# A change to a kernel

A Trainium2 kernel in raw Bass. Each change is traced through the code before it is run; then its result is given, and at the end why.

## The inputs

From the reference program:

~~~python
D_MODEL = 1024
BATCH = 1
SEQ = 512
DEPTH = 2
CONV_WIDTH = 3
HEAD_DIM = 64
N_HEADS = D_MODEL // HEAD_DIM
N_KV_GROUPS = 4
HEADS_PER_GROUP = N_HEADS // N_KV_GROUPS
N_BRANCH = 3
N_KV_SLOTS = 2 * N_BRANCH
CMP_BLOCK = 32
CMP_STRIDE = 16
CMP_HIDDEN = 256
SLC_BLOCK = 64
N_SELECT = 16
WINDOW = 512
Q_BLOCK = 128
FORCE_BONUS = 1000.0
ROPE_THETA = 10000.0
N_GROUPS = 4
EXPERTS_PER_GROUP = 8
N_EXPERTS = N_GROUPS * EXPERTS_PER_GROUP
TOP_K_INNER = 2
D_EXPERT = D_MODEL // 2
DISPATCH_ROWS = 256
RMS_EPS = 1e-6
kernel_name = 'hybrid_shortconv_nsa_hmoe'
_drawn_inputs = setup_inputs
def setup_inputs(seed: int = 0) -> dict:
    key = jax.random.key(seed)
    ks = iter(jax.random.split(key, 32))
    f32 = jnp.float32
    def nrm(shape, scale):
        return jax.random.normal(next(ks), shape, f32) * scale
    d = D_MODEL
    n_a = DEPTH // 2
    n_b = DEPTH - n_a
    gd = N_KV_GROUPS * HEAD_DIM
    qd = N_HEADS * HEAD_DIM
    cin = CMP_BLOCK * HEAD_DIM
    return {
        'x': nrm((BATCH, SEQ, d), 1.0),
        'positions': jnp.tile(jnp.arange(SEQ, dtype=jnp.int32)[None, :], (BATCH, 1)),
        'norm_mix': 1.0 + nrm((DEPTH, d), 0.02),
        'norm_ffn': 1.0 + nrm((DEPTH, d), 0.02),
        'conv_w_in': nrm((n_a, d, 3 * d), d ** -0.5),
        'conv_w': nrm((n_a, CONV_WIDTH, d), CONV_WIDTH ** -0.5),
        'conv_w_out': nrm((n_a, d, d), d ** -0.5),
        'norm_kv': 1.0 + nrm((d,), 0.02),
        'w_kv': nrm((d, N_KV_SLOTS * gd), d ** -0.5),
        'cmp_pos_k': nrm((CMP_BLOCK, HEAD_DIM), 0.1),
        'cmp_w1_k': nrm((cin, CMP_HIDDEN), cin ** -0.5),
        'cmp_w2_k': nrm((CMP_HIDDEN, HEAD_DIM), CMP_HIDDEN ** -0.5),
        'cmp_pos_v': nrm((CMP_BLOCK, HEAD_DIM), 0.1),
        'cmp_w1_v': nrm((cin, CMP_HIDDEN), cin ** -0.5),
        'cmp_w2_v': nrm((CMP_HIDDEN, HEAD_DIM), CMP_HIDDEN ** -0.5),
        'attn_w_in': nrm((n_b, d, qd + N_BRANCH * N_HEADS), d ** -0.5),
        'attn_w_out': nrm((n_b, qd, d), qd ** -0.5),
        'router_group_w': nrm((DEPTH, d, N_GROUPS), d ** -0.5),
        'router_group_b': nrm((DEPTH, N_GROUPS), 0.01),
        'router_expert_w': nrm((DEPTH, d, N_EXPERTS), d ** -0.5),
        'router_expert_b': nrm((DEPTH, N_EXPERTS), 0.01),
        'expert_w_gate': nrm((DEPTH, N_EXPERTS, d, D_EXPERT), d ** -0.5),
        'expert_w_up': nrm((DEPTH, N_EXPERTS, d, D_EXPERT), d ** -0.5),
        'expert_w_down': nrm((DEPTH, N_EXPERTS, D_EXPERT, d), D_EXPERT ** -0.5),
        'norm_final': 1.0 + nrm((d,), 0.02),
    }
def setup_inputs(seed=0):
    import zlib
    import numpy as np
    out = dict(_drawn_inputs(seed))
    spreads = {}
    factors = {'norm_kv': 6.137,
     'cmp_pos_k': 6.974,
     'router_group_b': 24.514,
     'norm_final': 8.478,
     'cmp_pos_v': 6.065}
    for name, (base, spread) in spreads.items():
        noise = np.random.default_rng([zlib.crc32(name.encode()), seed]).standard_normal(out[name].shape)
        drawn = base * np.exp(spread * noise) if base else spread * noise
        out[name] = __import__('jax').numpy.asarray(drawn.astype(out[name].dtype))
    for name, factor in factors.items():
        out[name] = (out[name] * factor).astype(out[name].dtype)
    return out
~~~

## The kernel

This version passes the check below. Parts that the changes do not touch are left out, as marked.

~~~python
import math
from contextlib import ExitStack
import concourse.bass as bass
from concourse import mybir
ALU = mybir.AluOpType
ACT = mybir.ActivationFunctionType
AX = mybir.AxisListType
F32 = mybir.dt.float32
F32R = mybir.dt.float32r
BF16 = mybir.dt.bfloat16
I32 = mybir.dt.int32
U32 = mybir.dt.uint32
P = 128
S = 512
D = 1024
NT = S // P
NK = D // P
EPS = 1e-6
NEG = -1e30
HD = 64
NH = 16
NG = 4
HPG = NH // NG
NBR = 3
CMP = 32
STRIDE = 16
NCMP = (S - CMP) // STRIDE + 1
NBLK = 32
HID = 256
NJ = CMP // 2
# ... lines 31 to 35 left out
G = 4
EPG = 8
E = G * EPG
F = D // 2
KF = F // P
C = 64
N_OVF = 2 * S // C
# ... lines 43 to 51 stand in the diff
HK = NK // 2
NCH = E + N_OVF
NTK = 2 * NT
class Chain:
    def __init__(self, eng, sem, base=0):
        self.eng, self.sem, self.n, self.base = eng, sem, 0, base
    def step(self, ins):
        self.n += 1
        ins.then_inc(self.sem, 1)
        self.eng.wait_ge(self.sem, self.base + self.n)
class Mem:
    pass
def program(nc, a, out):
    with ExitStack() as ctx:
        m = Mem()
        m.a, m.out = a, out
        def sb(name, shape, dt=F32):
            return ctx.enter_context(nc.sbuf_tensor(name, shape, dt))
        def sem(name):
            return ctx.enter_context(nc.semaphore(name))
# ... lines 72 to 75 left out
        m.sem = stage_sem
# ... lines 77 to 80 left out
        m.before = sb("before", [P, P], BF16)
        m.ones = sb("ones", [P, P], BF16)
        m.iota = sb("iota", [P, S])
        m.ss = sb("ss", [P, 9])
        m.rstd = sb("rstd", [P, 6, NT])
# ... lines 86 to 91 left out
        m.banks = ctx.enter_context(nc.psum_tensor("ps", [P, 8, 512], F32))
        m.ps = [m.banks[:, i, :] for i in range(8)]
        m.rows_x = [nc.dram_tensor(f"rows_x{L}", (S, D), F32, kind="Internal").ap() for L in range(2)]
# ... lines 95 to 98 left out
        m.kT, m.v, m.qr, m.spare = overlay(
            nc, "left", ("a_kT", [P, 2, NG, S], F32), ("a_v", [P, 2, NT, 2, NG, HD], F32),
            ("a_qr", [P, NK, S], F32), ("a_spare", [P, 4 * PIECE], F32))
        m.v = m.v[:, 0]
        with ExitStack() as layer:
# ... lines 104 to 111 stand in the diff
            moe_memory(nc, m, 1, layer)
            with ExitStack() as stage:
# ... lines 114 to 125 stand in the diff
def overlay(nc, side, *specs):
    with ExitStack() as ctx:
        return [ctx.enter_context(nc.sbuf_tensor(name, shape, dt, side=side)) for name, shape, dt in specs]
# ... lines 129 to 136 left out
    m.coded = m.sem("code_set")
# ... lines 138 to 166 left out
class Norm:
    def __init__(self, m, name, n):
        self.m, self.n = m, n
        self.sq, self.ms, self.rt = m.sem(name + "_squares"), m.sem(name + "_mean"), m.sem(name + "_root")
        self.own, self.xn = m.sem(name + "_own"), m.sem(name + "_normed")
        self.tr = m.sem(name + "_transposed")
        self.steps = None
    def scalar_tile(self, act, t, junk):
        m = self.m
        act.activation(junk, m.x[:, t, :], ACT.Square, accum_out=m.ss[:, t:t + 1]).then_inc(self.sq, 1)
        act.wait_ge(self.ms, t + 1)
        act.activation(m.rstd[:, self.n, t:t + 1], m.ss[:, 4 + t:5 + t], ACT.Sqrt, scale=-2.0).then_inc(self.rt, 1)
    def vector_mean(self, dve, t):
        m = self.m
        dve.wait_ge(self.sq, t + 1)
        dve.tensor_scalar(m.ss[:, 4 + t:5 + t], m.ss[:, t:t + 1], -0.5 / D, -0.5 * EPS, ALU.mult, ALU.add).then_inc(self.ms, 1)
    def vector_root(self, dve, t):
        m = self.m
        self.steps = self.steps or Chain(dve, self.own)
        own, ms, rs, tmp = self.steps, m.ss[:, 4 + t:5 + t], m.rstd[:, self.n, t:t + 1], m.ss[:, 8:9]
        dve.wait_ge(self.rt, t + 1)
        own.step(dve.reciprocal(rs, rs))
        own.step(dve.scalar_tensor_tensor(out=tmp, in0=rs, scalar=rs, in1=ms, op0=ALU.mult, op1=ALU.mult))
        own.step(dve.scalar_tensor_tensor(out=rs, in0=tmp, scalar=1.5, in1=rs, op0=ALU.add, op1=ALU.mult))
# ... lines 191 to 200 stand in the diff
                    tr.then_inc(self.tr, 1)
def conv_mixer(nc, m, r, hT, u, csb, y):
    a = m.a
    CW = 256
    NCH = D // CW
    with ExitStack() as ctx:
        def sb(name, shape, dt=F32):
            return ctx.enter_context(nc.sbuf_tensor(name, shape, dt))
        gated = sb("c_gated", [P, NK, S])
        gain = sb("c_gain", [P, NK])
# ... lines 211 to 213 left out
        xn = gated.rearrange("p k s -> p (k s)").rearrange("p (t d) -> p t d", t=NT)
        nrm = Norm(m, "c", 0)
        s_gain, s_cw, s_wout = m.sem("c_gain_in"), m.sem("c_cw_in"), m.sem("c_wout_in")
# ... lines 217 to 223 left out
        def _(sp):
            with nc.allow_non_contiguous_dma(reason="small vectors"):
                sp.dma_start(gain[:], a["norm_mix"][0].rearrange("(p k) -> p k", k=NK)).then_inc(s_gain, 16)
                sp.dma_start(cw[:], a["conv_w"][0].rearrange("w (j p) -> p w j", p=P)).then_inc(s_cw, 16)
# ... lines 228 to 232 left out
            sp.dma_start(wout[:], a["conv_w_out"][0].rearrange("(j p) n -> p j n", p=P)).then_inc(s_wout, 16)
# ... lines 234 to 240 stand in the diff
            act.activation(m.rstd[:, 4, 0:1], m.part[:], ACT.Sqrt)
# ... lines 242 to 245 left out
            for k in range(0, NK, 2):
                act.wait_ge(nrm.tr, k + 1)
# ... lines 248 to 288 left out
        def _(pe):
            nrm.tensor(pe, xn)
            for j in range(NK):
# ... lines 292 to 294 left out
                for i, c in enumerate((1, 2, 0)):
# ... lines 296 to 302 left out
                    mm.then_inc(s_proj, 1)
# ... lines 304 to 306 left out
PIECES = (("expert_w_gate", 0), ("expert_w_up", 0), ("expert_w_gate", 1), ("expert_w_up", 1),
# ... lines 308 to 313 stand in the diff
    rows = "e (h p k) n -> h e p (k n)" if name == "expert_w_down" else "e (p h k) n -> h e p (k n)"
    w = m.a[name][L].rearrange(rows, p=P, h=2)[half]
    w = w[e] if isinstance(e, int) else w[bass.ds(e, 1)].rearrange("e p n -> (e p) n")
    sp.dma_start(ring(m, L, p), w).then_inc(m.load[L][p % NR], 16)
def prefetch(sp, m, L, pieces):
    for p in pieces:
        load_piece(sp, m, L, p, p // NPIECE)
def by_k(x):
    return x.rearrange("p (q k) -> p k q", k=NK)
def by_k_out(x):
    return x.rearrange("p (k q) -> p k q", k=NK)
# ... lines 325 to 358 stand in the diff
        self.far = sb(tmp, "far", [P, NCH])
        self.both = sb(tmp, "both", [P, NT, E], BF16)
        self.t4 = sb(tmp, "t4", [P, 2, G])
        self.c1 = sb(tmp, "c1", [P, 4])
        self.one, self.base = sb(tmp, "one", [P, E]), sb(tmp, "base", [P, 2, E])
        self.ovn, self.begin = sb(tmp, "ovn", [P, E]), sb(tmp, "begin", [P, E])
        self.nsum = sb(tmp, "nsum", [P, 1])
        self.s_o, self.s_res = sem("out"), sem("res")
        self.s_sq, self.s_ms, self.s_rt, self.s_xn = sem("squares"), sem("mean"), sem("root"), sem("normed")
        self.s_tr, self.s_ev = [sem("turned_low"), sem("turned_high")], [sem("hT_act"), sem("hT_dve")]
        self.s_wg = sem("weights_scaled")
        self.s_lg, self.s_one, self.s_rank, self.s_slots = sem("logits"), sem("onehot"), sem("ranks"), sem("slots_ready")
# ... lines 371 to 387 stand in the diff
        for t in range(NT):
            if t == NT - 1:
# ... lines 390 to 396 stand in the diff
            pe.wait_ge(self.s_res, 2 * t + h + 1)
            pe.wait_ge(self.s_ev[h], t)
            for k in range(4 * h, 4 * h + 4):
                tr = pe.transpose(m.ps[4 + h][:, k % 4 * P:(k % 4 + 1) * P], m.x[:, t, k * P:(k + 1) * P], m.ident[:])
            tr.then_inc(self.s_tr[h], 1)
# ... lines 402 to 443 left out
    def tensor_table(self, pe, bank, rows, cols, halves):
        for i in range(NTK):
            for u in range(halves):
                mm = pe.matmul(bank[u * C:(u + 1) * C, 0:NCH], rows[:, i, :], cols[:, i, :],
                               start=(i == 0), stop=(i == NTK - 1))
        return mm
    def scalar(self, act):
# ... lines 451 to 457 stand in the diff
            act.wait_ge(self.s_tr[0], t + 1)
            if t >= 2:
# ... lines 460 to 468 stand in the diff
    def first_rows(self, pool):
# ... lines 470 to 479 stand in the diff
                                bounds_check=S - 1, oob_is_err=False).then_inc(self.s_rows[q % 2], 16)
    def vector(self, dve):
        m = self.m
        own = Chain(dve, self.s_own)
# ... lines 484 to 487 left out
        def root(t):
            ms, rs, tmp = m.ss[:, 4 + t:5 + t], m.rstd[:, self.n, t:t + 1], self.nsum[:]
            dve.wait_ge(self.s_sq, t + 1)
            dve.tensor_scalar(ms, m.ss[:, t:t + 1], -0.5 / D, -0.5 * EPS, ALU.mult, ALU.add).then_inc(self.s_ms, 1)
# ... lines 492 to 504 stand in the diff
                dve.wait_ge(self.s_lg, t - 1)
            dve.tensor_copy(self.hT[:, t % 2, 4:8, :].rearrange("p k q -> p (k q)"), m.ps[5][:]).then_inc(self.s_ev[1], 1)
        def first_max(vals, n, top, scratch):
            own.step(dve.tensor_reduce(top, vals, AX.X, ALU.max))
            own.step(dve.scalar_tensor_tensor(out=scratch, in0=vals, scalar=top, in1=self.falling[:, 0:n],
                                              op0=ALU.is_equal, op1=ALU.mult))
# ... lines 511 to 542 stand in the diff
            rank = m.ps[7][:, 0:NT * E].rearrange("p (t e) -> p t e", t=NT)
            cnt = m.ps[7][:, NT * E:(NT + 1) * E]
            ovn, begin = self.ovn[:], self.begin[:]
            def each(x):
                return x.unsqueeze(1).broadcast_to([P, NT, E])
            dve.tensor_tensor(self.w[:, 0, :], self.top[:, 1, :], self.top[:, 0, :], ALU.subtract).then_inc(self.s_ge, 1)
# ... lines 549 to 552 left out
            own.step(dve.tensor_tensor_scan(self.inc[:], self.one[:], ovn, 0.0, ALU.mult, ALU.add))
# ... lines 554 to 567 stand in the diff
            col, row = self.pos[:, 0], self.pos[:, 1]
            own.step(dve.tensor_scalar(col, slot, 0.5 - C / 2, MAGIC * C, ALU.add, ALU.add))
            own.step(dve.tensor_scalar(col, col, MAGIC * C, None, ALU.subtract))
            own.step(dve.tensor_tensor(row, slot, col, ALU.subtract))
            dve.tensor_tensor(self.chot[:], self.col[:].unsqueeze(1).broadcast_to([P, NTK, NCH]),
                              col.unsqueeze(2).broadcast_to([P, NTK, NCH]), ALU.is_equal).then_inc(self.s_own, 1)
# ... lines 574 to 588 left out
        for t in range(NT):
# ... lines 590 to 594 left out
            add(t, 1)
# ... lines 596 to 602 stand in the diff
        slots()
# ... lines 604 to 606 left out
        own = Chain(dve, self.s_own2)
# ... lines 608 to 622 left out
def may_wait(eng, s, v):
    if not isinstance(v, int) or v > 0:
        eng.wait_ge(s, v)
def experts(nc, m, L, r):
    with ExitStack() as ctx:
        def sb(name, shape, dt=F32):
# ... lines 629 to 634 stand in the diff
        hid, sg = sg_hid[0:C, :], sg_hid[C:P, :]
        hT = sb("hT", [P, KF, C])
# ... lines 637 to 643 stand in the diff
        s_ht, s_hev = sem("h_transposed"), sem("h_evicted")
        s_wt, s_wtab = sem("weight_table"), sem("weight_table_copied")
        s_yhi, s_ylo, s_pick = sem("y_high"), sem("y_low"), sem("picked")
# ... lines 647 to 658 stand in the diff
            return c % PAIR if c < E else PAIR
        def pe_turn(pe, n):
            q, h = n // 2, n % 2
            pe.wait_ge(r.s_rows[q % 2], 16 * (q // 2 + 1))
            wait(pe, s_xev, n)
# ... lines 664 to 682 left out
        def pe_transpose(pe, c):
            wait(pe, s_hid, c + 1)
            wait(pe, s_hev, c)
            for i in range(KF):
                h, kk = i // 2, i % 2
                tr = pe.transpose(ps_h[:, i * C:(i + 1) * C], hid[:, h * (F // 2) + kk:(h + 1) * (F // 2):2],
                                  m.ident[0:C, 0:C])
# ... lines 690 to 709 stand in the diff
                        half, last = slice(n * C, (n + 1) * C), c == chunks[-1] and part is ylo
                        mm = pe.matmul(banks[n][:], pick[half, pick_place(c), t * P:(t + 1) * P],
# ... lines 712 to 722 stand in the diff
            if PAIR <= c < E:
                for t in (2 * (c % 2), 2 * (c % 2) + 1):
                    pe_tile(pe, (PAIR * q, PAIR * q + 1), t, 4 * q + t)
            if c == 0:
                pe.wait_ge(r.s_cw, 1)
                r.tensor_table(pe, ps_c[0][0], r.rhot[:].bitcast(F32), r.cwts[:], 2).then_inc(s_wt, 1)
# ... lines 729 to 736 left out
        def act_step(act, c):
            wait(act, s_used, c * NPIECE + 4)
            wait(act, s_hid, c)
            act.activation(sg, ps_gu[C:2 * C, :], ACT.Silu).then_inc(s_sg, 1)
            wait(act, s_used, c * NPIECE + 6)
            if c == 0:
                act.wait_ge(s_wtab, 1)
            if 4 <= c < E:
# ... lines 745 to 751 stand in the diff
                pool.wait_ge(s_xt, 2 * q - 2)
                r.gather(pool, q)
        def dve_pick(dve, c):
            if PAIR <= c < E:
                dve.wait_ge(s_comb, 8 * (c // PAIR))
            if c > E:
                dve.wait_ge(s_comb, 2 * LAST + 8 * (c - E))
            dve.tensor_scalar(pick[:, pick_place(c), :], m.iota[:], r.tok[:, c:c + 1], None, ALU.is_equal
                              ).then_inc(s_pick, 1)
        def dve_turned(dve, n):
# ... lines 762 to 781 stand in the diff
            wait(dve, s_sg, c + 1)
            wait(dve, s_ht, c)
            dve.tensor_tensor(hid, sg, ps_gu[0:C, :], ALU.mult).then_inc(s_hid, 1)
            if c == 0:
                dve.wait_ge(s_wt, 1)
                dve.tensor_copy(wtab[:], ps_c[0][0][:, 0:NCH]).then_inc(s_wtab, 1)
                dve.wait_ge(s_wtab, 1)
            q, t = c // PAIR - 1, 2 * (c % 2)
            if PAIR <= c < E:
                dve_add(dve, t, 4 * q + t)
            wait(dve, s_ht, c + 1)
            wait(dve, s_used, c * NPIECE)
            dve.tensor_copy(hT[:].rearrange("p k c -> p (k c)"), ps_h[:, 0:KF * C]).then_inc(s_hev, 1)
            if c + PAIR < NCH:
                dve_turned(dve, c + PAIR)
            if PAIR <= c < E:
                dve_add(dve, t + 1, 4 * q + t + 1)
            if c < E and c % PAIR:
                for i in (c - 1, c):
                    dve_pick(dve, i)
            if c >= E:
                dve_pick(dve, c)
                dve_low(dve, c)
                for t in range(NT):
                    dve_add(dve, t, LAST + 4 * (c - E) + t)
        def overflow(eng, step):
            eng.wait_ge(r.s_table, 1)
            n = eng.value_load(m.novf[0:1, 0:1], min_val=0, max_val=N_OVF)
            with eng.If(0 < n):
                with ExitStack() as nest:
                    for j in range(N_OVF):
                        if j:
                            nest.enter_context(eng.If(j < n))
                        step(E + j)
                eng.nop()
        block = ctx.enter_context(nc.Block())
        @block.sync
        def _(sp):
            def step(c):
                e = c
                if c >= E:
                    e = sp.value_load(m.ovf_e[0:1, c - E + 1:c - E + 2], min_val=0, max_val=E - 1)
                for p in range(NPIECE * c, NPIECE * (c + 1)):
                    if p >= NR:
# ... lines 826 to 837 stand in the diff
                with nc.allow_non_contiguous_dma(reason="small vectors"):
# ... lines 839 to 854 left out
        def _(act):
# ... lines 856 to 858 left out
            act.activation(m.rstd[:, 5, 0:1], m.part[:], ACT.Sqrt)
            for t in range(NT):
                act.wait_ge(s_sum, 2 * t + 2)
# ... lines 862 to 867 stand in the diff
        @block.vector
# ... lines 869 to 875 stand in the diff
                width = D if t < NT - 1 else 512
                for c in range(0, D, width):
# ... lines 878 to 884 left out
            for n in range(PAIR):
# ... lines 886 to 893 stand in the diff
                    nrm.vector_mean(dve, t - 1)
# ... lines 895 to 902 left out
        def _(pe):
# ... lines 904 to 908 left out
            pe.wait_ge(s_add, 2 * LAST)
            for t in range(NT):
# ... lines 911 to 916 stand in the diff
    return m.raw[:, 0:2, :].rearrange("p b (k n) -> p b k n", k=NK)
# ... lines 918 to 923 left out
def shared_kv(nc, m, ctx):
    a = m.a
    NF = 4 + 4 + 8
    NB = NG * NCMP
    def keep(name, shape, dt=F32):
# ... lines 929 to 932 left out
    with ExitStack() as tmp:
        def sb(name, shape, dt=F32):
            return tmp.enter_context(nc.sbuf_tensor("b_" + name, shape, dt))
# ... lines 936 to 942 stand in the diff
        wv = m.raw[:, 4:6, :].rearrange("p b (k n) -> p b k n", k=NK)
        gain, pos, freq = m.kv_scale, sb("pos", [P, 2, NJ]), sb("freq", [P, 1])
        wg, w2 = sb("wg", [P, NK, NH * NBR]), sb("w2", [P, 2, 2, HD])
        rope, posi = sb("rope", [P, 2, S]), sb("posi", [P, S], I32)
        raw, prod = sb("rawk", [P, 2, S]), sb("prod", [P, 2, 2, S])
# ... lines 948 to 952 left out
        hid, t1 = (cv_flat[:, i * S:(i + 1) * S].rearrange("p (i n) -> p i n", i=2) for i in range(2))
# ... lines 954 to 960 stand in the diff
# ... lines 961 to 965 left out
        s_two, s_blk, s_mask, s_zero = m.sem("b_two"), m.sem("b_blocks"), m.sem("b_masks"), m.sem("b_zeroed")
        s_gate, s_g, s_ge = m.sem("b_gate_products"), m.sem("b_gate"), m.sem("b_gate_exp")
        s_hid, s_hs, s_th, s_gelu = m.sem("z_hidden"), m.sem("z_hid_sb"), m.sem("z_tanh"), m.sem("z_gelu")
        s_tr, s_hT, s_out, s_kc = m.sem("z_tr"), m.sem("z_hT"), m.sem("z_out"), m.sem("z_kc")
# ... lines 970 to 1002 left out
        def _(pool):
# ... lines 1004 to 1010 left out
            for t in range(NT):
                pool.affine_select(out=cmask[:, t, :], in_=cmask[:, t, :], compare_op=ALU.is_ge, fill=NEG,
                                   base=t * P - (CMP - 1), pattern=[[-STRIDE, NBLK]],
                                   channel_multiplier=1).then_inc(s_mask, 1)
        @block.scalar
# ... lines 1016 to 1022 stand in the diff
                act.wait_ge(s_feat, i + 1)
                act.activation(cvT[:, i // 2, i % 2, :], m.ps[FB[i % 3]][:], ACT.Copy).then_inc(s_raw, 1)
# ... lines 1025 to 1087 left out
        def _(dve):
            own = Chain(dve, s_own)
# ... lines 1090 to 1096 stand in the diff
                dve.wait_ge(s_pos, 16 * 5)
# ... lines 1098 to 1257 left out
            for t in range(NT):
# ... lines 1259 to 1265 stand in the diff
                if i >= 3:
# ... lines 1267 to 1394 left out
def attention(nc, m, r):
    a = m.a
    with ExitStack() as ctx:
        def sb(name, shape, dt=F32):
            return ctx.enter_context(nc.sbuf_tensor("t_" + name, shape, dt))
        oT = m.q
        wout = m.raw[:, 2:6, :].rearrange("p q (j n) -> p (q j) n", n=D)
        NB = 4
# ... lines 1403 to 1406 left out
        TB, OB = (4, 5), (6, 7)
# ... lines 1408 to 1413 left out
        before = [sum(t + 1 for t, g, b in steps[:i]) for i in range(len(steps) + 1)]
# ... lines 1415 to 1418 left out
        def wait_moved(eng, n):
            eng.wait_ge(s_prT[mover[n]], mover[:n + 1].count(mover[n]))
# ... lines 1421 to 1424 left out
        def _(sp):
            sp.dma_start(wout[:], a["attn_w_out"][0].rearrange("(j p) n -> p j n", p=P)).then_inc(s_wo, 16)
# ... lines 1427 to 1433 stand in the diff
            r.first_rows(pool)
# ... lines 1435 to 1554 left out
    half = HD // 2
# ... lines 1556 to 1562 left out
~~~

## The check

Each version is built for the chip and then run in the instruction-level simulator with its race detector on. The run must end, and the outputs must be finite and agree with the reference within bounds. A version can fail by a data race, a semaphore race, a deadlock, NaN or inf, wrong values, a read of memory that it has not written, or a refusal by the build. The simulator fills memory that was never written with NaN and refuses most reads of bytes that still belong to an earlier tile. The race detector takes semaphore waits and drains, with what follows from them, as order. Queue order serves between TensorE's matmuls and transposes, except in the row-tile case below; on another engine it does not order a compute instruction's write after an earlier compute instruction's read, whatever the distance. It also counts as data races, when nothing orders them, two engines on one PSUM bank and 32-partition quadrant, reads included; two matmuls from different row tiles of one tiling mode into one bank and quadrant; and two Pool instructions in which different Q7 cores both read or both write the same 16 partitions, the cores being counted from each operand's start partition. A wait on an engine's compute instruction covers its earlier compute instructions. Most reads of SBUF or PSUM bytes last written under another tensor's name are refused, padding included.

## Change 1, to the kernel above

~~~diff
--- before.py
+++ after.py
@@ -43,9 +43,10 @@
 FAR = 4096.0
 NPIECE = 6
 PIECE = 2048
-NR = 16
-ORDER = ((0, 1, 2, 3, 4, 5, 6, 7, 12, 13, 14, 15, 8, 9, 10, 11),
-         (0, 1, 6, 7, 12, 13, 14, 15, 2, 3, 4, 5, 8, 9, 10, 11))
+NR0 = 16
+NR = 17
+ORDER = ((0, 1, 2, 3, 4, 5, 6, 7, 12, 13, 14, 15, 8, 9, 10, 11, 16),
+         (0, 1, 6, 7, 12, 13, 14, 15, 2, 3, 4, 5, 8, 9, 10, 11, 16))
 NL = G + E
 PAIR = 2
 GS = PAIR * C
@@ -104,8 +105,9 @@
             moe_memory(nc, m, 0, layer)
             with ExitStack() as stage:
                 r = Router(nc, m, 0, layer, stage)
-                conv_mixer(nc, m, r, *right(nc, stage, ("c_hT", [P, NK, S], F32), ("c_u", [P, 2, S + 2], F32)),
-                           *[r.rows[:, i, :].rearrange("p (b s) -> p b s", b=2) for i in range(2)])
+                c = right(nc, stage, ("c_hT", [P, NK, S], F32), ("c_u", [P, 2, S + 2], F32))
+                r.work(c[0][:].rearrange("p k s -> p (k s)"))
+                conv_mixer(nc, m, r, *c, *[r.rows[:, i, :].rearrange("p (b s) -> p b s", b=2) for i in range(2)])
             experts(nc, m, 0, r)
         recycle_semaphores(nc, m)
         with ExitStack() as layer:
@@ -114,12 +116,12 @@
                 shared_kv(nc, m, stage)
                 m.prT, = overlay(nc, "right", ("t_prT", [P, 4, NT, S], F32))
                 r = Router(nc, m, 1, layer, stage)
-                right(nc, stage, ("t_prT_rest", [P, 3840], F32))
+                r.work(right(nc, stage, ("r1_work", [P, NK * S], F32))[0][:])
                 attention(nc, m, r)
             experts(nc, m, 1, r)
 def moe_memory(nc, m, L, ctx):
     m.load[L] = [m.sem(f"load{L}_{q}") for q in range(NR)]
-    m.raw2 = ctx.enter_context(nc.sbuf_tensor(f"raw2_{L}", [P, NR - NPIECE, PIECE], F32))
+    m.raw2 = ctx.enter_context(nc.sbuf_tensor(f"raw2_{L}", [P, NR0 - NPIECE, PIECE], F32))
     m.slot = ctx.enter_context(nc.sbuf_tensor(f"m{L}_slot", [P, NT, 2], F32))
 def right(nc, ctx, *specs):
     return [ctx.enter_context(nc.sbuf_tensor(name, shape, dt, side="right")) for name, shape, dt in specs]
@@ -191,10 +193,9 @@
     def vector_normed(self, dve, xn, t):
         dve.tensor_scalar(by_k_out(xn[:, t, :]), by_k(self.m.x[:, t, :]), self.m.rstd[:, self.n, t:t + 1], None,
                           ALU.mult).then_inc(self.xn, 1)
-    def tensor(self, pe, xn, waiting=True):
+    def tensor(self, pe, xn):
         for t in range(NT):
-            if waiting:
-                pe.wait_ge(self.xn, t + 1)
+            pe.wait_ge(self.xn, t + 1)
             for k in range(NK):
                 tr = pe.transpose(self.m.ps[k][:, t * P:(t + 1) * P], xn[:, t, k * P:(k + 1) * P], self.m.ident[:])
                 if t == NT - 1:
@@ -234,7 +235,7 @@
             prefetch(sp, m, 0, range(NPIECE))
             sp.wait_ge(s_proj, 3 * NK)
             r.sync_weights(sp)
-            prefetch(sp, m, 0, (6, 7))
+            prefetch(sp, m, 0, (6, 7, 12, 13, 14, 15))
             r.sync_ring(sp)
         @block.scalar
         def _(act):
@@ -308,6 +309,8 @@
           ("expert_w_down", 0), ("expert_w_down", 1))
 def ring(m, L, p):
     slot = ORDER[L][p % NR]
+    if slot >= NR0:
+        return m.raw3[:, slot - NR0, :]
     return m.raw[:, slot, :] if slot < NPIECE else m.raw2[:, slot - NPIECE, :]
 def load_piece(sp, m, L, p, e):
     name, half = PIECES[p % NPIECE]
@@ -325,34 +328,25 @@
 class Router:
     def __init__(self, nc, m, L, keep, tmp):
         self.nc, self.m, self.L = nc, m, L
-        area, used = m.raw2[:, 2:6, :].rearrange("p s x -> p (s x)"), [0]
-        def cut(*shape):
-            n = math.prod(shape)
-            used[0] += n
-            x = area[:, used[0] - n:used[0]]
-            if len(shape) == 2:
-                x = x.rearrange("p (a b) -> p a b", a=shape[0])
-            if len(shape) == 3:
-                x = x.rearrange("p (a b c) -> p a b c", a=shape[0], b=shape[1])
-            return x
         def sb(ctx, name, shape, dt=F32):
             side = "right" if ctx is keep else "left"
             return ctx.enter_context(nc.sbuf_tensor(f"r{L}_{name}", shape, dt, side=side))
         def sem(name):
             return m.sem(f"r{L}_{name}")
-        self.xn, self.hT, self.gb = cut(NT, D), cut(2, NK, P), cut(D)
-        self.wr, self.bias, self.lg = cut(NK, NL), cut(NL), cut(NL)
-        self.el, self.t32, self.falling = cut(E), cut(E), cut(E)
-        self.oh, self.slot, self.late = cut(2, NT, E), cut(NT, E), cut(NT, E)
-        self.gain = cut(NK)
-        assert used[0] <= 4 * PIECE
+        self.wr, self.bias, self.lg = sb(tmp, "wr", [P, NK, NL]), sb(tmp, "bias", [P, NL]), sb(tmp, "lg", [P, NL])
+        self.el, self.t32, self.falling = sb(tmp, "el", [P, E]), sb(tmp, "t32", [P, E]), sb(tmp, "falling", [P, E])
+        self.oh, self.slot = sb(tmp, "oh", [P, 2, NT, E]), sb(tmp, "slot", [P, NT, E])
+        self.late, self.gain = sb(tmp, "late", [P, NT, E]), sb(tmp, "gain", [P, NK])
+        self.gp = sb(keep, "gp", [P, NK])
         self.inc = sb(keep, "inc", [P, E])
         self.gl, self.gexp = sb(keep, "gl", [P, NT, G]), sb(keep, "gexp", [P, NT, G])
         self.top = sb(keep, "top", [P, 2, NT])
         self.w = sb(keep, "w", [P, 4, NT])
         self.tab, self.tabf = sb(keep, "tab", [1, N_OVF, E]), sb(keep, "tabf", [1, N_OVF + 1])
-        self.rhot, self.chot = sb(keep, "rhot", [P, NTK, C], F32R), sb(keep, "chot", [P, NTK, NCH])
-        self.ctok, self.cwts = sb(keep, "ctok", [P, NTK, NCH], F32R), sb(keep, "cwts", [P, NTK, NCH])
+        self.rhot, self.chot, self.ctok, self.cwts = overlay(
+            nc, "right", (f"r{L}_rhot", [P, NTK, C], F32R), (f"r{L}_chot", [P, NTK, NCH], F32),
+            (f"r{L}_ctok", [P, NTK, NCH], F32R), (f"r{L}_cwts", [P, NTK, NCH], F32))
+        self.coded = sb(keep, "coded", [P, NTK * (C + 3 * NCH)])
         self.idx, self.tok = sb(keep, "idx", [P, NCH // PAIR], U32), sb(keep, "tok", [P, NCH])
         self.rows = sb(keep, "rows", [P, 2, D])
         self.pos, self.col = sb(tmp, "pos", [P, 2, NTK]), sb(tmp, "col", [P, NCH])
@@ -371,17 +365,21 @@
         self.s_ge, self.s_e = sem("exp_ready"), sem("exp_done")
         self.s_hot, self.s_tok, self.s_idx = sem("places_coded"), sem("tokens_found"), sem("indices")
         self.s_out, self.s_rows, self.s_zero = sem("x_out"), [sem("rows_even"), sem("rows_odd")], sem("rows_zeroed")
-        self.s_cw = sem("weights_coded")
+        self.s_cw, self.s_root = sem("weights_coded"), sem("rms_inverted")
         self.s_w, self.s_gb, self.s_own, self.s_own2 = sem("weights_in"), sem("gain_in"), sem("own"), sem("own_tail")
         self.s_table = sem("overflow_table")
         self.n = 1 + 2 * L
+    def work(self, place):
+        half = NK * S // 2
+        self.xn = place[:, 0:half].rearrange("p (b d) -> p b d", b=2)
+        self.hT = place[:, half:2 * half].rearrange("p (b k q) -> p b k q", b=2, k=NK)
     def sync_weights(self, sp):
         a, L = self.m.a, self.L
-        sp.dma_start(self.gb, a["norm_ffn"][L:L + 1, :].broadcast_to([P, D])).then_inc(self.s_gb, 16)
         with self.nc.allow_non_contiguous_dma(reason="router weights are 1% of the bytes"):
             sp.dma_start(self.wr[:, :, 0:G], a["router_group_w"][L].rearrange("(k p) g -> p k g", p=P)).then_inc(self.s_w, 16)
             sp.dma_start(self.wr[:, :, G:], a["router_expert_w"][L].rearrange("(k p) g -> p k g", p=P)).then_inc(self.s_w, 16)
-            sp.dma_start(self.gain, a["norm_ffn"][L].rearrange("(k p) -> p k", p=P)).then_inc(self.s_w, 16)
+            sp.dma_start(self.gp[:], a["norm_ffn"][L].rearrange("(p k) -> p k", k=NK)).then_inc(self.s_gb, 16)
+            sp.dma_start(self.gain[:], a["norm_ffn"][L].rearrange("(k p) -> p k", p=P)).then_inc(self.s_w, 16)
             sp.dma_start(self.bias[:, 0:G], a["router_group_b"][L:L + 1, :].broadcast_to([P, G])).then_inc(self.s_w, 16)
             sp.dma_start(self.bias[:, G:], a["router_expert_b"][L:L + 1, :].broadcast_to([P, E])).then_inc(self.s_w, 16)
     def sync_ring(self, sp):
@@ -390,7 +388,7 @@
                 sp.wait_ge(self.s_o, 2 * NT)
                 prefetch(sp, self.m, self.L, range(8, 12))
             sp.wait_ge(self.s_xn, t + 1)
-            sp.dma_start(self.m.rows_x[self.L][t * P:(t + 1) * P, :], self.xn[:, t, :]).then_inc(self.s_out, 16)
+            sp.dma_start(self.m.rows_x[self.L][t * P:(t + 1) * P, :], self.xn[:, t % 2, :]).then_inc(self.s_out, 16)
     def tensor(self, pe, feats, w):
         m = self.m
         def turn(t, h):
@@ -451,7 +449,9 @@
         m = self.m
         def squares(t):
             act.wait_ge(self.s_res, 2 * t + 2)
-            act.activation(self.xn[:, t, :], m.x[:, t, :], ACT.Square, accum_out=m.ss[:, t:t + 1]).then_inc(self.s_sq, 1)
+            if t >= 2:
+                act.wait_ge(self.s_out, 16 * (t - 1))
+            act.activation(self.xn[:, t % 2, :], m.x[:, t, :], ACT.Square, accum_out=m.ss[:, t:t + 1]).then_inc(self.s_sq, 1)
             act.wait_ge(self.s_ms, t + 1)
             act.activation(m.rstd[:, self.n, t:t + 1], m.ss[:, 4 + t:5 + t], ACT.Sqrt, scale=-2.0).then_inc(self.s_rt, 1)
         def moved(t):
@@ -460,9 +460,14 @@
                 act.wait_ge(self.s_lg, t - 1)
             act.activation(self.hT[:, t % 2, 0:4, :].rearrange("p k q -> p (k q)"), m.ps[4][:], ACT.Copy
                            ).then_inc(self.s_ev[0], 1)
+        def normed(t):
+            act.wait_ge(self.s_root, t + 1)
+            act.activation(by_k_out(self.xn[:, t % 2, :]), by_k(m.x[:, t, :]), ACT.Copy,
+                           scale=m.rstd[:, self.n, t:t + 1]).then_inc(self.s_xn, 1)
         for t in range(NT):
             moved(t)
             squares(t)
+            normed(t)
         act.wait_ge(self.s_ge, 1)
         act.activation(self.gexp[:], self.gl[:], ACT.Exp).then_inc(self.s_e, 1)
         act.activation(self.w[:, 1, :], self.w[:, 0, :], ACT.Exp).then_inc(self.s_e, 1)
@@ -470,10 +475,6 @@
         pool.wait_ge(self.s_o, 1)
         pool.memset(self.rows[:], 0.0).then_inc(self.s_zero, 1)
         pool.wait_ge(self.s_zero, 1)
-        pool.wait_ge(self.s_idx, 2)
-        pool.wait_ge(self.s_out, 16 * NT)
-        for q in range(2):
-            self.gather(pool, q)
     def gather(self, pool, q):
         pool.indirect_dma_start(out=self.rows[:, q % 2, :], out_offset=None, in_=self.m.rows_x[self.L][:, :],
                                 in_offset=bass.IndirectOffsetOnAxis(ap=self.idx[:, q:q + 1], axis=0),
@@ -492,13 +493,8 @@
             dve.wait_ge(self.s_rt, t + 1)
             own.step(dve.reciprocal(rs, rs))
             own.step(dve.scalar_tensor_tensor(out=tmp, in0=rs, scalar=rs, in1=ms, op0=ALU.mult, op1=ALU.mult))
-            own.step(dve.scalar_tensor_tensor(out=rs, in0=tmp, scalar=1.5, in1=rs, op0=ALU.add, op1=ALU.mult))
-        def normed(t):
-            if t == 0:
-                dve.wait_ge(self.s_gb, 16)
-            dve.scalar_tensor_tensor(out=by_k_out(self.xn[:, t, :]), in0=by_k(m.x[:, t, :]),
-                                     scalar=m.rstd[:, self.n, t:t + 1], in1=by_k(self.gb),
-                                     op0=ALU.mult, op1=ALU.mult).then_inc(self.s_xn, 1)
+            dve.scalar_tensor_tensor(out=rs, in0=tmp, scalar=1.5, in1=rs, op0=ALU.add, op1=ALU.mult).then_inc(self.s_root, 1)
+            dve.wait_ge(self.s_root, t + 1)
         def moved(t):
             dve.wait_ge(self.s_tr[1], t + 1)
             if t >= 2:
@@ -511,32 +507,32 @@
             own.step(dve.tensor_reduce(self.c1[:, 0:1], scratch, AX.X, ALU.max))
         def choose(t):
             dve.wait_ge(self.s_lg, t + 1)
-            own.step(dve.scalar_tensor_tensor(out=self.lg, in0=m.ps[6][:, t * NL:(t + 1) * NL],
-                                              scalar=m.rstd[:, self.n, t:t + 1], in1=self.bias,
+            own.step(dve.scalar_tensor_tensor(out=self.lg[:], in0=m.ps[6][:, t * NL:(t + 1) * NL],
+                                              scalar=m.rstd[:, self.n, t:t + 1], in1=self.bias[:],
                                               op0=ALU.mult, op1=ALU.add))
             gl, neg = self.lg[:, 0:G], self.t4[:, 1, :]
             first_max(gl, G, self.c1[:, 1:2], self.t4[:, 0, :])
             own.step(dve.tensor_scalar(neg, self.t4[:, 0, :], self.c1[:, 0:1], NEG, ALU.not_equal, ALU.mult))
-            own.step(dve.tensor_tensor(self.el.rearrange("p (g e) -> p g e", g=G),
+            own.step(dve.tensor_tensor(self.el[:].rearrange("p (g e) -> p g e", g=G),
                                        self.lg[:, G:].rearrange("p (g e) -> p g e", g=G),
                                        neg.unsqueeze(2).broadcast_to([P, G, EPG]), ALU.add))
             own.step(dve.tensor_scalar(self.gl[:, t, :], gl, self.c1[:, 1:2], None, ALU.subtract))
             for k in range(2):
-                first_max(self.el, E, self.top[:, k, t:t + 1], self.t32)
-                own.step(dve.tensor_scalar(self.oh[:, k, t, :], self.t32, self.c1[:, 0:1], None, ALU.is_equal))
+                first_max(self.el[:], E, self.top[:, k, t:t + 1], self.t32[:])
+                own.step(dve.tensor_scalar(self.oh[:, k, t, :], self.t32[:], self.c1[:, 0:1], None, ALU.is_equal))
                 if k == 0:
-                    own.step(dve.scalar_tensor_tensor(out=self.el, in0=self.oh[:, 0, t, :], scalar=NEG, in1=self.el,
+                    own.step(dve.scalar_tensor_tensor(out=self.el[:], in0=self.oh[:, 0, t, :], scalar=NEG, in1=self.el[:],
                                                       op0=ALU.mult, op1=ALU.add))
             dve.tensor_tensor(self.both[:, t, :], self.oh[:, 0, t, :], self.oh[:, 1, t, :], ALU.add).then_inc(self.s_one, 1)
         def constants():
-            own.step(dve.tensor_scalar(self.falling, m.iota[:, 0:E], -1.0, 64.0, ALU.mult, ALU.add))
+            own.step(dve.tensor_scalar(self.falling[:], m.iota[:, 0:E], -1.0, 64.0, ALU.mult, ALU.add))
             own.step(dve.memset(self.one[:], 1.0))
             own.step(dve.tensor_scalar(self.col[:], m.iota[:, 0:NCH], float(C), None, ALU.mult))
             own.step(dve.tensor_scalar(self.base[:, 0, :], m.iota[:, 0:E], float(C), None, ALU.mult))
             own.step(dve.tensor_scalar(self.base[:, 1, :], m.iota[:, 0:E], -float(C), float(C * E - C), ALU.mult, ALU.add))
         def scaled_weights():
             dve.wait_ge(self.s_w, 80)
-            dve.tensor_tensor(self.wr, self.wr, self.gain.unsqueeze(2).broadcast_to([P, NK, NL]), ALU.mult
+            dve.tensor_tensor(self.wr[:], self.wr[:], self.gain[:].unsqueeze(2).broadcast_to([P, NK, NL]), ALU.mult
                               ).then_inc(self.s_wg, 1)
             dve.wait_ge(self.s_wg, 1)
         def slots():
@@ -554,14 +550,14 @@
             own.step(dve.tensor_tensor(begin, self.inc[:], ovn, ALU.subtract))
             own.step(dve.scalar_tensor_tensor(out=begin, in0=begin, scalar=float(C), in1=self.base[:, 1, :],
                                               op0=ALU.mult, op1=ALU.add))
-            own.step(dve.scalar_tensor_tensor(out=self.late, in0=rank, scalar=float(C) - 0.5, in1=each(begin),
+            own.step(dve.scalar_tensor_tensor(out=self.late[:], in0=rank, scalar=float(C) - 0.5, in1=each(begin),
                                               op0=ALU.is_gt, op1=ALU.mult))
-            own.step(dve.tensor_tensor(self.slot, rank, each(self.base[:, 0, :]), ALU.add))
-            own.step(dve.tensor_tensor(self.slot, self.slot, self.late, ALU.add))
+            own.step(dve.tensor_tensor(self.slot[:], rank, each(self.base[:, 0, :]), ALU.add))
+            own.step(dve.tensor_tensor(self.slot[:], self.slot[:], self.late[:], ALU.add))
             for k in range(2):
-                c = dve.tensor_tensor(self.oh[:, k], self.slot, self.oh[:, k], ALU.mult)
+                c = dve.tensor_tensor(self.oh[:, k], self.slot[:], self.oh[:, k], ALU.mult)
             own.step(c)
-            dve.tensor_reduce(m.slot[:].rearrange("p t k -> p k t"), self.oh, AX.X, ALU.add).then_inc(self.s_slots, 1)
+            dve.tensor_reduce(m.slot[:].rearrange("p t k -> p k t"), self.oh[:], AX.X, ALU.add).then_inc(self.s_slots, 1)
             dve.wait_ge(self.s_slots, 1)
         def table():
             slot = m.slot[:].rearrange("p t k -> p (t k)")
@@ -596,7 +592,6 @@
             if t == NT - 1:
                 moved(t)
             root(t)
-            normed(t)
             if t < NT - 1:
                 moved(t)
         choose(NT - 1)
@@ -629,6 +624,7 @@
             return ctx.enter_context(nc.sbuf_tensor(f"e{L}_{name}", shape, dt))
         def sem(name):
             return m.sem(f"e{L}_{name}")
+        m.raw3 = sb("raw3", [P, NR - NR0, PIECE])
         rows = r.rows
         xT = sb("xT", [P, 2, NK, GS])
         sg_hid = sb("sg_hid", [P, F])
@@ -637,7 +633,7 @@
         yhi, ylo = sb("yhi", [P, 4, 512], F32R), sb("ylo", [P, 4, 512], F32R)
         pick = sb("pick", [P, 3, S], F32R)
         wtab = sb("wtab", [P, NCH])
-        gb = sb("gb", [P, D]) if L else None
+        gb = r.coded[:, 0:D]
         s_xt, s_xev = sem("x_transposed"), sem("x_evicted")
         s_used = sem("weights_used")
         s_sg, s_hid = sem("silu"), sem("hidden")
@@ -647,12 +643,21 @@
         s_comb, s_add = sem("combined"), sem("added")
         s_last, s_sum = sem("last_combined"), sem("last_added")
         s_gb, s_y, s_out = sem("gain_in"), sem("scaled"), sem("out")
-        ps_gu, ps_h, ps_y, ps_t = m.ps[0], m.ps[3], m.ps[4], m.ps[6]
+        s_olo = sem("overflow_low")
+        ps_gu, ps_h, ps_t = m.ps[0], m.ps[3], m.ps[6]
         ps_c = ((m.ps[1], m.ps[2]), (m.ps[5], m.ps[7]))
         load = m.load[L]
         wait = may_wait
         nrm = Norm(m, f"e{L}_next", 4 if L else 2)
+        next_xn = m.qr[:].rearrange("p k s -> p (k s)").rearrange("p (t d) -> p t d", t=NT)
         LAST = 4 * (E // PAIR - 1)
+        def ps_y(c):
+            return m.ps[4 if c < E else 5]
+        def low_done(eng, c):
+            if c < E:
+                wait(eng, s_ylo, c + 1)
+            else:
+                eng.wait_ge(s_olo, c - E + 1)
         def y_place(c):
             return c % 4 if c < E else (c - E) % 2
         def pick_place(c):
@@ -690,20 +695,23 @@
             tr.then_inc(s_ht, 1)
         def pe_down(pe, c):
             wait(pe, s_hev, c + 1)
-            wait(pe, s_ylo, c)
+            if c == E:
+                pe.wait_ge(s_add, 2 * LAST)
+            else:
+                low_done(pe, c - 1)
             for h in range(2):
                 p = NPIECE * c + 4 + h
                 wait(pe, load[p % NR], p // NR * 16 + 16)
                 for kk in range(2):
                     for n in range(2):
-                        mm = pe.matmul(ps_y[n * C:(n + 1) * C, :], hT[:, 2 * h + kk, :],
+                        mm = pe.matmul(ps_y(c)[n * C:(n + 1) * C, :], hT[:, 2 * h + kk, :],
                                        ring(m, L, p)[:, kk * D + n * 512:kk * D + (n + 1) * 512],
                                        start=(h == 0 and kk == 0), stop=(h == 1 and kk == 1))
                 mm.then_inc(s_used, 1)
         def pe_combine(pe, chunks, t, banks, done):
             for c in chunks:
                 pe.wait_ge(s_pick, c + 1)
-                pe.wait_ge(s_ylo, c + 1)
+                low_done(pe, c)
             for c in chunks:
                 for part in (yhi, ylo):
                     for n in range(2):
@@ -712,11 +720,13 @@
                                        part[half, y_place(c), :], start=(c == chunks[0] and part is yhi), stop=last)
                         if last:
                             mm.then_inc(done, 1)
+        def tile_banks(i):
+            return ps_c[i % 2 if i < LAST else 0]
         def pe_tile(pe, chunks, t, i):
-            wait(pe, s_add, 2 * (i - 1))
+            wait(pe, s_add, 2 * (i - 1) if i < LAST else 2 * i)
             if i == 0:
                 pe.wait_ge(s_wtab, 1)
-            pe_combine(pe, chunks, t, ps_c[i % 2], s_comb)
+            pe_combine(pe, chunks, t, tile_banks(i), s_comb)
         def pe_step(pe, c):
             pe_gate_up(pe, c)
             q = c // PAIR - 1
@@ -745,7 +755,7 @@
                 act.wait_ge(s_comb, 8 * (c // 2 - 1))
             if c >= E:
                 act.wait_ge(s_comb, 2 * LAST + 8 * max(c - E - 1, 0))
-            act.activation(yhi[:, y_place(c), :], ps_y[:], ACT.Copy, scale=wtab[:, c:c + 1]).then_inc(s_yhi, 1)
+            act.activation(yhi[:, y_place(c), :], ps_y(c)[:], ACT.Copy, scale=wtab[:, c:c + 1]).then_inc(s_yhi, 1)
         def pool_step(pool, c):
             q = c // PAIR + 2
             if c % PAIR == 0 and q < NCH // PAIR:
@@ -762,20 +772,23 @@
             q, h = n // 2, n % 2
             wait(dve, s_xt, n + 1)
             wait(dve, s_used, (2 * q - 4) * NPIECE + 2 * NPIECE)
-            dve.tensor_copy(xT[:, q % 2, h * HK:(h + 1) * HK, :].rearrange("p k s -> p (k s)"), ps_t[:]
-                            ).then_inc(s_xev, 1)
+            if n == 0:
+                dve.wait_ge(r.s_gb, 16)
+            dve.tensor_tensor(xT[:, q % 2, h * HK:(h + 1) * HK, :], ps_t[:].rearrange("p (k s) -> p k s", k=HK),
+                              r.gp[:, h * HK:(h + 1) * HK].unsqueeze(2).broadcast_to([P, HK, GS]), ALU.mult
+                              ).then_inc(s_xev, 1)
         def dve_low(dve, c):
             dve.wait_ge(s_yhi, c + 1)
-            dve.scalar_tensor_tensor(out=ylo[:, y_place(c), :], in0=ps_y[:], scalar=wtab[:, c:c + 1],
+            dve.scalar_tensor_tensor(out=ylo[:, y_place(c), :], in0=ps_y(c)[:], scalar=wtab[:, c:c + 1],
                                      in1=yhi[:, y_place(c), :].bitcast(F32), op0=ALU.mult, op1=ALU.subtract
-                                     ).then_inc(s_ylo, 1)
+                                     ).then_inc(s_ylo if c < E else s_olo, 1)
         def dve_sum(dve, t, n, bank, done):
             x = m.x[:, t, n * 512:(n + 1) * 512]
             return dve.tensor_tensor(x, x, bank[:], ALU.add).then_inc(done, 1)
         def dve_add(dve, t, i):
             for n in range(2):
                 dve.wait_ge(s_comb, 2 * i + n + 1)
-                dve_sum(dve, t, n, ps_c[i % 2][n], s_add)
+                dve_sum(dve, t, n, tile_banks(i)[n], s_add)
         def dve_step(dve, c):
             if 0 < c < E:
                 dve_low(dve, c - 1)
@@ -826,12 +839,13 @@
                         sp.wait_ge(s_used, p - NR + 1)
                         load_piece(sp, m, L, p, e)
             sp.wait_ge(r.s_out, 16 * NT)
-            prefetch(sp, m, L, range(12, NR))
-            if L:
-                sp.dma_start(gb[:], m.a["norm_final"].rearrange("(a d) -> a d", a=1).broadcast_to([P, D])
-                             ).then_inc(s_gb, 16)
+            prefetch(sp, m, L, range(NR0, NR))
             for c in range(E):
                 step(c)
+                if L and c == 2:
+                    sp.wait_ge(s_wt, 1)
+                    sp.dma_start(gb, m.a["norm_final"].rearrange("(a d) -> a d", a=1).broadcast_to([P, D])
+                                 ).then_inc(s_gb, 16)
             overflow(sp, step)
             if L == 0:
                 sp.wait_ge(s_last, 1)
@@ -862,6 +876,10 @@
                 nrm.scalar_tile(act, t, xT[:, t % 2].rearrange("p k s -> p (k s)"))
         @block.gpsimd
         def _(pool):
+            pool.wait_ge(r.s_idx, 2)
+            pool.wait_ge(r.s_out, 16 * NT)
+            for q in range(2):
+                r.gather(pool, q)
             for c in range(E):
                 pool_step(pool, c)
             overflow(pool, lambda c: pool_step(pool, c))
@@ -869,7 +887,7 @@
         def _(dve):
             def scaled(t):
                 if L == 0:
-                    nrm.vector_normed(dve, m.qr[:].rearrange("p k s -> p (k s)").rearrange("p (t d) -> p t d", t=NT), t)
+                    nrm.vector_normed(dve, next_xn, t)
                     return
                 if t == 0:
                     dve.wait_ge(s_gb, 16)
@@ -886,8 +904,8 @@
                 dve_turned(dve, n)
             for c in range(E):
                 dve_step(dve, c)
+            overflow(dve, lambda c: dve_step(dve, c))
             dve_low(dve, E - 1)
-            overflow(dve, lambda c: dve_step(dve, c))
             for t in range(NT):
                 last_add(t, 0)
                 if t:
@@ -911,6 +929,9 @@
                 if t >= 2:
                     pe.wait_ge(s_sum, 2 * (t - 1))
                 pe_combine(pe, (E - 2, E - 1), t, ps_c[t % 2], s_last)
+            if L == 0:
+                pe.wait_ge(s_sum, 2 * NT)
+                nrm.tensor(pe, next_xn)
 N_SHARED = 2
 KV_COLS = [("w_kv", 0), ("w_kv", 256)] + [("attn_w_in", 256 * i) for i in range(4)] + [("w_kv", 512), ("w_kv", 1024)]
 def kv_weights(m):
@@ -936,7 +957,6 @@
         hkv, hq = (m.spare[:, i * NK * S:(i + 1) * NK * S].rearrange("p (k s) -> p k s", k=NK) for i in range(2))
         blk = m.kT[:].rearrange("p b g s -> p (b g s)")[:, 0:2 * NJ * NB].rearrange(
             "p (i j g c) -> p i j g c", i=2, j=NJ, g=NG)
-        xn = m.qr[:].rearrange("p k s -> p (k s)").rearrange("p (t d) -> p t d", t=NT)
         ang = m.qr[:, 0:3, :]
         wk = kv_weights(m)
         w1 = [m.raw[:, r:r + 2, :].rearrange("p h (j n) -> p (h j) n", n=HID) for r in (4, 2)]
@@ -954,7 +974,6 @@
         hT = cv_flat[:, 2 * S:2 * S + 4 * NB].rearrange("p (i k n) -> p i k n", i=2, k=2)
         pc = two_flat[:, 0:2 * S].rearrange("p (b n c) -> p b n c", b=2, c=NBLK)
         pcT = two_flat[:, 2 * S:4 * S].rearrange("p (b q) -> p b q", b=2)
-        nrm = Norm(m, "b", 5)
         FB, VB, SB, PB = (7, 0, 1), (3, 6), (3, 5), (2, 4)
         BANK_G, BANK_T = 4, 6
         HB = (5, 6)
@@ -1016,7 +1035,6 @@
         def _(act):
             act.wait_ge(s_gain, 32)
             def turned(i, k):
-                act.wait_ge(nrm.tr, k + 1)
                 act.activation((hkv, hq)[i][:, k, :], m.ps[k][:], ACT.Copy, scale=gain[:, i, k:k + 1]
                                ).then_inc((s_kv, s_q)[i][0], 1)
             def compressed_source(i):
@@ -1090,7 +1108,6 @@
             dve.wait_ge(s_gain, 32)
             for i in range(2):
                 for k in range(4):
-                    dve.wait_ge(nrm.tr, k + 1)
                     dve.tensor_scalar((hkv, hq)[i][:, k, :], m.ps[k][:], gain[:, i, k:k + 1], None, ALU.mult
                                       ).then_inc((s_kv, s_q)[i][1], 1)
             def angles():
@@ -1259,7 +1276,6 @@
                 values(t)
         @block.tensor
         def _(pe):
-            nrm.tensor(pe, xn, waiting=False)
             def feature(i):
                 n = i // 2
                 pe.wait_ge(s_wk[n % 2], 16 * (n // 2 + 1))
@@ -1427,7 +1443,7 @@
             prefetch(sp, m, 1, (0, 1))
             sp.wait_ge(s_oT, len(steps) // N_SHARED)
             r.sync_weights(sp)
-            prefetch(sp, m, 1, range(2, 8))
+            prefetch(sp, m, 1, (2, 3, 4, 5, 6, 7, 12, 13, 14, 15))
             r.sync_ring(sp)
         @block.gpsimd
         def _(pool):
~~~

### Trace

1. The diff, hunk by hunk.
- Constants: `NR` 16 to 17, `NR0 = 16`, ORDER gains slot 16.
- Main body: `r.work` gets `c_hT` (layer 0) or a new right tensor `r1_work` of NK*S floats (layer 1), replacing `t_prT_rest`.
- `moe_memory`: `raw2` stays at 10 slots; load semaphores become 17.
- `Norm.tensor`: the `waiting` flag goes.
- conv prefetch: pieces 12 to 15 are loaded early.
- `ring`: slot 16 is `m.raw3`.
- Router: small tensors become their own `tmp` tensors; `rhot, chot, ctok, cwts` become an overlay, and `coded` is a keep tensor; `gp`, `s_root` are new.
- `xn` has two buffers; the scalar engine writes it; the gain moves to `dve_turned`.
- `first_rows` loses its gathers; they move to the experts Pool block.
- experts: `raw3`, `gb = r.coded[:, 0:D]`, `s_olo`, `ps_y(c)`, `tile_banks`, `low_done`, reordered `dve_low(E-1)`, and layer 0 runs the next norm's transposes.
- shared_kv: `nrm`, `xn`, the transposes and the waits on `nrm.tr` go.
- attention prefetch: pieces 12 to 15 early.

2. Ring order. Layer 0 slot of piece p is ORDER[0][p]: pieces 8 to 11 map to slots 12,13,14,15 and pieces 12 to 15 to slots 8 to 11. `raw2` begins at slot 6, so slots 8 to 11 are `raw2[:, 2:6]`, which was the router's `area`. That area is no longer used by the router, so the early load of 12 to 15 is possible if nobody else uses it. Layer 1's slots for 12 to 15 are the same 8 to 11. Piece 16 goes to `raw3`, which is allocated inside `experts`, after the stage closes. `prefetch(range(NR0, NR))` loads piece 16 after `r.s_out` reaches 64. The load of p >= 17 waits `s_used >= p - 17 + 1`, which is piece p-17 used. The semaphore `load[p % 17]` with `p // 17 * 16 + 16` is consistent in `pe_down`; `pe_gate_up` is left out, but `pe_down` uses the same NR names.

3. Does the step loop load piece 16 twice? The step issues pieces `p >= NR`, so 16 is skipped there. It closes. The load wait on overflow pieces uses the same count. Values loaded with `e` for c >= E hold as before.

4. `raw3` bytes: where does the tensor lie, and does earlier work still run on it? `sb("raw3")` is on the left stack in `experts`, which begins after the stage's tensors (left: `tmp` router tensors; right: `c_hT`, `c_u`) are released. Bytes below it could be the router's `wr`, `oh` and so on, or conv's tensors. The DMA into `raw3` waits only `r.s_out >= 16*NT`. Router blocks end at a `Block` exit in conv_mixer or attention; the Block of experts starts afterwards. Whether Block exit joins engines is what the earlier layout also relied on: `xT`, `sg_hid` and `wtab` sit on the same left space. The DMAs are not joined by an engine barrier alone: the `rows_x` stores read `xn`, in `c_hT`; `s_out` covers those. The weights DMAs were waited on through `s_w` 80 by the vector engine. `s_gb` for `gp` targets a keep tensor. It closes.

5. Who writes `coded` before its reads? `gb = r.coded[:, 0:D]`; `rhot, chot, ctok, cwts` are an overlay, entered and exited at once on the right, and `coded` then takes the same right space with NTK*(C + 3*NCH) floats: 8*(64+3*48) = 1664 floats = 6656 bytes, NCH being 32 + 16 = 48. The overlay's sizes: rhot 2048 bytes, three of 1536, total 6656. So `coded` covers exactly those bytes. `gb` is written by DMA under `coded` at 0 to 4096 bytes and read under `coded`. rhot is read by `tensor_table` at c == 0 under name `rhot`. The gb DMA waits `s_wt >= 1`, after c == 2's pieces. `s_wt` is raised by the last table matmul, which reads `rhot` and `cwts`. Readers of `chot` and `ctok` run earlier. Writers `cwts` are read by that matmul. It closes.

6. Does `s_wt` waiting on SP after step(2) deadlock? step(2) loads pieces up to 17, since p in 12..17 and only 17 >= 17; that waits `s_used >= 1`. Table matmul runs at c == 0 in pe_step after `pe_gate_up`, needing pieces 0 to 3, all prefetched. It closes.

7. `xn` two buffers. `squares(t)` writes `xn[:, t%2]` as junk after `s_out >= 16*(t-1)` for t >= 2. For t=2 the wait is 16, for t=3 it is 32. Buffer 0 was stored by the DMA of t=0. With several DMAs sharing `s_out`, 16 can be met by partial counts: is DMA t=1 issued before DMA 0 ends? SP issues store 1 after `s_xn >= 2`, and the engines do not wait for store 0. Then `s_out >= 16` may be filled by increments of both stores, which is precisely the case the Trainium skill warns of under the DMA page: two DMAs in flight sharing one semaphore, a wait for 16*(k+1) passing before DMA k has landed. Is store 1 ordered after the wait? `s_xn >= 2` comes from scalar `normed(1)`, which precedes `squares(2)` on the scalar engine. So store 1 may be in flight when the scalar engine waits for `s_out >= 16`. The intermediate value is ambiguous: the wait can be met by different increments.

8. Does SP serialise the stores? `sync_ring` prints, per t, `if ...: sp.wait_ge(self.s_o, 2*NT)` with the prefetch of 8 to 11, then `sp.wait_ge(self.s_xn, t + 1)`, then `sp.dma_start(...).then_inc(self.s_out, 16)`. No wait on `s_out` lies between them; the hunk header prints the loop from line 388, and the only line hidden before it in the loop (389) is the condition or the `for`. The loop lines 387 to 393 are: `def sync_ring`, one `for` line and one `if` line of which the diff hunk omits only the two between. Old line 386 is the `def`, shown as hunk context; the `for` and the `if` are 387 to 389. There is room for no wait except one hidden line. The count: the hunk `-371,20` ends at 390 and the hunk `-390,7` starts at 390. Correction: the hunk headed `-371` ends at line 387, and lines 388 and 389 are printed in the kernel as `for t in range(NT):` and `if t == NT - 1:`. The whole loop is therefore visible and holds no wait on `s_out`.

9. Trips of step 7. At t=0, `xn` buffer 0 is written, `s_xn` is 1, and store 0 starts. At t=1, buffer 1 is written without any `s_out` wait, `s_xn` is 2, and store 1 starts. At t=2, ACT waits for 16 with stores 0 and 1 both possibly in flight; 8 from each would meet it. `squares(2)` would then overwrite buffer 0 while store 0 still reads it. At t=3 the wait for 32 can be met by stores 1 and 2 together with store 0: store 2 starts at `s_xn` 3, before `squares(3)`. The old code waited only for the full total of 64, where all increments are needed. Could another chain prove store 0 finished before store 1 begins? `normed(1)` waits for `s_root` 2, from DVE, which depends on `s_sq`, `s_rt` and nothing of `s_out`. No such chain exists.

10. Gain path. `dve_turned` multiplies rows by `gp`, laid out `(p k)`, with `xn` in the `by_k_out` order, so column k*128+q of `xn` is feature q*8+k. The transposed block k has partition q, feature q*8+k, and `gp[q,k]` is that feature. The values agree. The first trip waits for `s_gb` 16, whose only DMA is the `gp` load.

11. Bank 5 in overflow. `ps_y(c)` for c >= E is bank 5, which is `ps_c[1][0]`. `pe_down(E)` waits for `s_add` 2*LAST, so all regular tile sums from banks 5 and 7 are done. Overflow tiles use `ps_c[0]`, banks 1 and 2. Bank 4 keeps chunk 31 until the later `dve_low(E - 1)`. The final combine at t=1 writes bank 5 after the overflow `low_done` waits. It closes.

12. Deadlock over the move of `dve_low(E - 1)`: overflow matmuls wait for `s_olo` rather than `s_ylo`, so they do not need chunk 31's low part. The final `pe_combine` waits for `s_ylo` 32, given after overflow by DVE, which needs only `s_yhi` 32. It closes.

13. Next norm. PE waits for `s_sum` 8 before transposing into all banks; DVE has read them by then, and `next_xn` is awaited through `nrm.xn`. shared_kv's dropped waits then rest on the block boundary between the two, whose code is not printed. The moved gathers retain `s_idx` and `s_out` 64. `r1_work` may share bytes with `t_prT`, but its first write follows the first output matmuls through `s_res`. The SBUF total cannot be formed from the printed lines.

14. The first fault is the partial wait on `s_out` in `squares(2)`: two stores raise one semaphore, and the wait for 16 can be met by different increments. It occurs in layer 0 on the normal path. The overwrite of `xn` that it guards would be the data race behind it, but the ambiguous wait comes first. The remaining doubt is whether the detector takes two stores on one queue as ordered; the Trainium skill says that completion is not in order there. The forecast is a semaphore race.

Verdict before the run: it fails with a semaphore race (chance of passing: 22 in 100).

### Result

The version failed with a semaphore race.

~~~text
SemaphoreRace: Activation (I-219) waits for semaphore $147 r0_x_out >= 16, which can be met by SP (I-136) (incremented it to 16) and also by SP (I-138) (incremented it to 32): on hardware the wait may pass after either.
~~~

## Trying a fix

Steps 7 to 9 found it: Activation I-219 is the `r0_x_out` >= 16 wait of `squares(2)`, SP I-136 and I-138 are stores 0 and 1. Store 1 must follow store 0's sixteen increments; ordering the stores in `sync_ring` mends t = 3 and both layers, leaving the totals of 64.

~~~diff
--- before.py
+++ after.py
@@ -389,4 +389,5 @@
                 prefetch(sp, self.m, self.L, range(8, 12))
             sp.wait_ge(self.s_xn, t + 1)
+            may_wait(sp, self.s_out, 16 * t)
             sp.dma_start(self.m.rows_x[self.L][t * P:(t + 1) * P, :], self.xn[:, t % 2, :]).then_inc(self.s_out, 16)
     def tensor(self, pe, feats, w):
~~~

SP now issues store t only after `s_out` reaches 16 * t, so counts 16 and 32 belong to stores 0 and 1, and later increments follow the counted ones. No cycle appears: stores 0 and 1 need only `normed(0)` and `normed(1)`, which wait for no store. No semaphore or space is added. The remaining risk is a second fault hidden behind this one, chiefly in the transposes moved across the layer boundary or in `raw3` over freed bytes. Chance of passing: 77 in 100.

The patched version passed the check.

The run confirms the ordering in `sync_ring`; the patched version was not run on a chip. It cures the fault but adds more order than needed: stores 0 and 1, which use different buffers, no longer overlap. So "must" in the cause is too strong: a semaphore per buffer, as `s_rows` has, would also do. In the forecast, "need only" is false: patched store 1 also waits for store 0.

## Why change 1 failed

The rule comes from the Trainium skill's page on DMA: a wait for part of a semaphore's total is sound only if a DMA that it does not count cannot already be in flight and fill the count.

Before the change, four `xn` buffers needed no reuse wait, and the other waits took the full 64. A chip would be exposed too: partial increments of both stores can sum to 16, and the Square then overwrites `xn` while store 0 reads it (not run).

The trace in hindsight. Steps 7 to 9 decided it: the shared semaphore, the loop without a wait on it, and the trips at t=2 and t=3.

Step 8 is false where it says "the hunk `-371,20` ends at 390" and "one hidden line": that hunk holds 17 old lines and ends at 387, and no line is hidden. Its "Old line 386 is the `def`" and "the `for` and the `if` are 387 to 389" are false too: the `def` is line 387, and the `for` and the `if` are lines 388 and 389. The step corrects the hunk's end and the hidden line itself.

The result settles step 14's doubt: the detector does not take the two stores as ordered. With the stores in sequence in the patched version, the overwrite behind the wait is closed as well.

Step 4 rests on block exit, step 5 on `coded` landing on the overlay's bytes, step 13 on unprinted lines; the patched version leaves these alone and passed, which proves none of them separately.

To carry over. When a wait takes part of a DMA semaphore's total, as when a buffer count is cut, check whether a DMA that the wait does not count can raise that semaphore before the counted increments have all arrived. If so, give each buffer its own semaphore, or issue the uncounted DMA only after the wait or after the counted DMAs have completed.
